# A change to a kernel

A Trainium2 kernel in raw Bass. Each change is traced through the code before it is run; then its result is given, and at the end why.

## The inputs

From the reference program:

~~~python
D_MODEL = 1024
BATCH = 1
SEQ = 1024
DEPTH = 1
GRID_W = 64
CTX_LEN = 256
EPS = 1e-6
HY_WIDTH = D_MODEL // 2
HY_ORDER = 2
SHORT_CONV = 3
FILT_BANDS = 8
FILT_EMB = 1 + 2 * FILT_BANDS
FILT_HIDDEN = 64
DECAY_TARGET = 1e-2
FAST_DECAY_PCT = 0.3
SLOW_DECAY_PCT = 1.5
NA_HEADS = 8
NA_HEAD_DIM = 64
NA_WIDTH = NA_HEADS * NA_HEAD_DIM
NA_WIN_H = 8
NA_WIN_W = 16
NA_COL_BLOCK = 16
NA_COL_BAND = 32
N_EXPERTS = 16
EC_CAPACITY = 2
D_FF_EXPERT = 2816
COL_Q = 3 * HY_WIDTH
COL_K = COL_Q + NA_WIDTH
COL_V = COL_K + NA_WIDTH
COL_G_HY = COL_V + NA_WIDTH
COL_G_NA = COL_G_HY + D_MODEL
P_IN = COL_G_NA + D_MODEL
kernel_name = 'hybrid_hyena_natten_ec_dit_block'
~~~

The reference program's inputs, by name, type and shape:

~~~text
x: float32 [1, 1024, 1024]
c: float32 [1, 1024]
ctx: float32 [1, 256, 1024]
c_ctx: float32 [1024]
w_mod: float32 [1, 1024, 6144]
b_mod: float32 [1, 6144]
norm1_g: float32 [1, 1024]
norm2_g: float32 [1, 1024]
w_in: float32 [1, 1024, 5120]
b_in: float32 [1, 5120]
hy_short_w: float32 [1, 3, 1536]
hy_short_b: float32 [1, 1536]
hy_skip: float32 [1, 2, 512]
filt_w1: float32 [1, 17, 64]
filt_b1: float32 [1, 64]
filt_w2: float32 [1, 64, 64]
filt_b2: float32 [1, 64]
filt_w3: float32 [1, 64, 2048]
filt_freq: float32 [1, 64]
na_rpb: float32 [1, 8, 15, 31]
w_branch_hy: float32 [1, 512, 1024]
w_branch_na: float32 [1, 512, 1024]
w_out: float32 [1, 1024, 1024]
w_router: float32 [1, 1024, 16]
w_gate: float32 [1, 16, 1024, 2816]
w_up: float32 [1, 16, 1024, 2816]
w_down: float32 [1, 16, 2816, 1024]
final_g: float32 [1024]
~~~

## The kernel

This version passes the check below. Parts that the changes do not touch are left out, as marked.

~~~python
import math
from contextlib import ExitStack
import numpy as np
import concourse.bass as bass
from concourse import mybir
F32 = mybir.dt.float32
F32R = mybir.dt.float32r
U32 = mybir.dt.uint32
ALU = mybir.AluOpType
ACT = mybir.ActivationFunctionType
AX_X = mybir.AxisListType.X
P = 128
T = 1024
D = 1024
CTX = 256
W = T + CTX
KD = D // P
TT = T // P
NT = W // P
EPS = 1e-6
HY = 512
HEADS, HD = 8, 64
GRID_W = 64
ROWS = T // GRID_W
WIN_H, WIN_W = 8, 16
E_N, CAP, FF = 16, 128, 2816
FC = 64
FEMB = 17
# ... lines 29 to 34 stand in the diff
    def __init__(self, eng, sem):
        self.eng, self.sem, self.done, self.turn = eng, sem, 0, 0
    def inc(self, ins):
        ins.then_inc(self.sem, 1)
        self.done += 1
    def wait(self, but=0):
        self.eng.wait_ge(self.sem, self.turn + self.done - but)
    def then_wait(self, ins):
        self.inc(ins)
        self.wait()
# ... lines 45 to 50 left out
class Maker:
    def __init__(self, nc, ctx, phase=""):
        self.nc, self.ctx, self.phase = nc, ctx, phase
    def sb(self, name, shape, dt=F32, side="left"):
        return self.ctx.enter_context(self.nc.sbuf_tensor(self.phase + name, shape, dt, side=side))
    def psum(self, name, shape):
        return self.ctx.enter_context(self.nc.psum_tensor(self.phase + name, shape, F32))
    def sem(self, name):
        return self.ctx.enter_context(self.nc.semaphore(name))
def inverse_root(dve, dt, act_sqrt, var, root, inv, tmp):
    act_sqrt()
    dt.then_wait(dve.reciprocal(inv, root))
    dt.then_wait(dve.tensor_tensor(tmp, var, inv, ALU.mult))
    dt.then_wait(dve.tensor_tensor(tmp, tmp, inv, ALU.mult))
# ... lines 65 to 72 stand in the diff
        w_mod = m.sb("w_mod", [P, 2, KD, 512])
# ... lines 74 to 80 stand in the diff
        inv = m.sb("inv", [P, NT])
        tmp = m.sb("tmp", [P, NT])
        scale_col = m.sb("scale_col", [P, 2, KD])
        shift_col = m.sb("shift_col", [P, 2, KD])
        h_full = m.sb("h_full", [P, 2, 512])
# ... lines 86 to 99 stand in the diff
        with nc.Block() as block:
            @block.sync
            def _(sp):
                for n, (name, lo, hi) in enumerate((("norm1_g", C_NORM1, C_BIN), ("b_in", C_BIN, C_SW),
                                                    ("hy_short_w", C_SW, C_SB), ("hy_short_b", C_SB, C_SKIP),
                                                    ("hy_skip", C_SKIP, N_PAR))):
                    sp.dma_start(par_rows[lo:hi, :], a[name]).then_inc(rows_in, 16)
# ... lines 107 to 144 stand in the diff
                    if n >= 4:
                        pe.wait_ge(full_ready, n - 3)
                    for t in range(nt):
                        mm = pe.transpose(ps_x[:, n % 4, t * P:(t + 1) * P],
                                          x_raw[:, t0 + t, k * P:(k + 1) * P], ident[:])
                    mm.then_inc(xt_done, 1)
            @block.scalar
# ... lines 152 to 164 stand in the diff
                    cols = slice(t0 * P, (t0 + nt) * P)
                    sc, sh = scale_col[:, j, k:k + 1], shift_col[:, j, k:k + 1]
                    act.wait_ge(xt_done, n + 1)
                    act.activation(h_hi[:, k, cols], ps_x[:, n % 4, 0:nt * P], ACT.Identity, bias=sh, scale=sc)
                    if n >= 2:
                        act.wait_ge(lo_done, n - 1)
                    act.activation(h_full[:, n % 2, 0:nt * P], ps_x[:, n % 4, 0:nt * P], ACT.Identity,
                                   bias=sh, scale=sc).then_inc(full_ready, 1)
# ... lines 173 to 187 stand in the diff
                dve.tensor_copy(shift_col[:], col[:, 0])
                for j in range(2):
# ... lines 190 to 201 stand in the diff
                    dve.wait_ge(full_ready, n + 1)
                    dve.tensor_tensor(h_lo[:, k, cols], h_full[:, n % 2, 0:nt * P], h_hi[:, k, cols].bitcast(F32),
                                      ALU.subtract).then_inc(lo_done, 1)
SEG_HY, SEG_Q, SEG_K, SEG_V, SEG_G = (0, 6), (6, 2), (8, 2), (10, 2), (12, 8)
N_UNITS = P_IN // UNIT
def project(nc, sems, a, keep, v_tok):
    h_hi, h_lo, par = keep["h_hi"], keep["h_lo"], keep["par"]
    with ExitStack() as ctx:
# ... lines 210 to 221 left out
        w_in = [sems(f"w_in{s}") for s in range(2)]
# ... lines 223 to 231 left out
        with nc.Block() as block:
            @block.sync
            def _(sp):
                src = a["w_in"].rearrange("(k p) (u n) -> u p k n", p=P, n=UNIT)
                u_d = a["u_d"].rearrange("(c p) t -> c p t", p=P)
                qk_d = a["qk_d"].rearrange("(c p) t -> c p t", p=P)
                g_d = a["g_d"].rearrange("(c p) t -> c p t", p=P)
                def load(u, s):
                    sp.wait_ge(lo_ready, u + 1)
                    sp.dma_start(w_raw[:, s], src[u]).then_inc(w_in[s], 16)
# ... lines 242 to 449 left out
T_ROWS = 14
T_MIN = -6
HALF = P // 2
CTX0 = 5 * P
def attend(nc, sems, a, keep, v_tok, na_t):
    ident = keep["ident"]
    with ExitStack() as ctx:
# ... lines 457 to 492 left out
        with nc.Block() as block:
            @block.sync
            def _(sp):
# ... lines 496 to 498 left out
                for g in range(HEADS):
# ... lines 500 to 509 left out
                    for half in range(2):
                        src = bass.AP(rpb.tensor, (g * 15 + 1 - half) * P + 1, [[1, GRID_W], [P, T_ROWS], [1, GRID_W]])
# ... lines 512 to 565 left out
            def _(act):
# ... lines 567 to 569 left out
                def high(hh, which):
                    dst, src, done = ((q_two, q_raw, q_high), (k_hi, k_raw, k_high))[which]
# ... lines 572 to 600 left out
            def _(dve):
# ... lines 602 to 616 left out
                def make_table(turn, hh):
# ... lines 618 to 620 left out
                    for part, first in ((slice(0, HALF), 0), (slice(HALF, P), 1)):
                        src = table[part, hh, first - WIN_H // 2 - T_MIN:first + WIN_H // 2 - T_MIN]
# ... lines 623 to 628 left out
                with dve.Fori(0, PAIRS) as j:
                    dt.enter(j, 6 + 4 * UNITS)
                    for s in range(STEPS + 1):
                        if s < UNITS:
# ... lines 633 to 639 left out
                            dt.then_wait(dve.tensor_tensor_reduce(score[:, n % 2, 0:w], ps_s[:, n % 2, 0:w],
                                                                 bias.rearrange("p r c -> p (r c)"), 1.0, -3.0e38,
                                                                 ALU.add, ALU.max, top[:, n % 2, 0:1]))
                            dve.tensor_scalar(top[:, n % 2, 2:3], top[:, n % 2, 0:1], top[:, n % 2, 1:2], -1.0,
                                              ALU.max, ALU.mult).then_inc(max_ready, 1)
# ... lines 645 to 653 left out
                        if s >= TT + 5:
# ... lines 655 to 657 left out
                            dve.tensor_scalar(na_t[:, j, i * P:(i + 1) * P], ps_o[:, f % 2, 0:P], 1.0, None,
                                              ALU.mult).then_inc(used, 1)
                        if 2 <= s <= UNITS + 1:
                            n, i = s - 2, (s - 2) % TT
                            f = f_unit(n)
                            dt.then_wait(dve.tensor_tensor(sums[:, n % 4, 2:3], sums[:, n % 4, 0:1],
                                                           sums[:, n % 4, 1:2], ALU.add))
                            dt.then_wait(dve.reciprocal(sums[:, n % 4, 3:4], sums[:, n % 4, 2:3]))
                            dve.wait_ge(filled, FILLS * j + f + 3)
                            dve.tensor_scalar(na[:, i, n // TT * HD:(n // TT + 1) * HD], ps_o[:, f % 2, 0:HD],
                                              sums[:, n % 4, 3:4], None, ALU.mult).then_inc(used, 1)
# ... lines 669 to 688 stand in the diff
        decay = m.sb("decay", [P, 2, 2, HALF_C])
        seg = m.sb("seg", [P, 2, 2, 2, HALF_C])
# ... lines 691 to 706 stand in the diff
        decay_in = [sems(f"decay_in{s}") for s in range(2)]
        gate_in = [sems(f"gate_in{s}") for s in range(2)]
        a_order = []
        for q in range(PASSES):
            for i in range(NB):
# ... lines 712 to 714 left out
        a_at = {what: n for n, what in enumerate(a_order)}
        PER_A = len(a_order) // PASSES
        def split(p):
            return p // 2, p % 2
# ... lines 719 to 734 stand in the diff
                            sp.dma_start(decay[:, i % 2], decays[i][:, :, h * HALF_C:(h + 1) * HALF_C]
                                         ).then_inc(decay_in[i % 2], 16)
                        if p >= 0:
                            o, h = split(p)
                            if NB * p + i >= 2:
# ... lines 740 to 761 stand in the diff
                        n = 2 * (NB * q + i) + s
                        if n >= 2:
                            pe.wait_ge(tap_used, n - 1)
                        for d in range(2):
                            at = (2 * d + o) * HY + h * HALF_C
                            mm = pe.matmul(ps_tap[:, s, d * HALF_C:(d + 1) * HALF_C],
# ... lines 768 to 774 stand in the diff
                    q = p + 1
                    for i in range(NB):
                        if q < PASSES:
                            pe.wait_ge(tap_used, 2 * (NB * q + i) + 2)
                            for pl in range(4):
                                to = bank(("seg", q, i, pl))
                                for s in range(2):
                                    mm = pe.matmul(to, dft[:, s, pl, :], seg[:, i % 2, s].rearrange("p d c -> p (d c)"),
                                                   start=(s == 0), stop=(s == 1))
                                mm.then_inc(a_done, 1)
                            if NB * q + i + 1 < NB * PASSES:
                                taps((NB * q + i + 1) // NB, (i + 1) % NB)
# ... lines 787 to 792 stand in the diff
                                    mm = pe.transpose(to[:, (2 * t + c) * P:(2 * t + c + 1) * P],
                                                      y_t[:, 2 * h + c, (2 * i + t) * P:(2 * i + t + 1) * P], ident[:])
                            mm.then_inc(a_done, 1)
                            if i % 2:
                                pe.wait_ge(a_used, a_at["turn", q, i] + 1)
                                for pl in range(4):
                                    to = bank(("input", q, i // 2, pl)).rearrange("p (b c) -> p b c", b=2)
                                    for s in range(2):
# ... lines 801 to 806 stand in the diff
                            if n >= 2:
                                pe.wait_ge(out_used, n - 1)
                            for c in range(2):
                                for pl in range(4):
                                    mm = pe.matmul(ps_out[:, i % 2, c * BLK:(c + 1) * BLK],
                                                   yf[:, i % 2, pl, c * P:(c + 1) * P], idft[:, pl, :],
                                                   start=(pl == 0), stop=(pl == 3))
# ... lines 814 to 825 stand in the diff
                        if q >= 2 and i == 0:
                            act.wait_ge(y_ready, NB * (q - 2) + NB)
                        out = win[:, h, :, i, what[3], :]
                    else:
                        out = uf[:, h, 2 * i:2 * i + 2, what[3], :]
                    act.wait_ge(a_done, n + 1)
                    act.activation(out, src, ACT.Copy).then_inc(a_used, 1)
            @block.vector
            def _(dve):
# ... lines 835 to 858 stand in the diff
                        before = NB * q + i - 2
                        dve.wait_ge(a_done, a_at["seg", before // NB, before % NB, 3] + 1)
                    for s in range(2):
                        dve.wait_ge(tap_done, 2 * (NB * q + i) + s + 1)
                        ins = dve.tensor_tensor(
                            seg[:, i % 2, s], ps_tap[:, s, :].rearrange("p (d c) -> p d c", d=2),
                            decay[:, i % 2, s, :].unsqueeze(1).broadcast_to([P, 2, HALF_C]), ALU.mult)
                        if i == 0 and s == 0:
                            dt.then_wait(ins)
                            ins = dve.memset(seg[0:1, 0, 0, 1, :], 0.0)
                        ins.then_inc(tap_used, 1)
                def products(p, i):
                    h, y = p % 2, yf[:, i % 2]
                    planes = "p (e r) c -> p e r c"
                    if NB * p + i >= 2:
                        dve.wait_ge(out_done, NB * p + i - 1)
                    for j in range(NB):
# ... lines 876 to 881 left out
                        else:
                            dt.wait(1)
                            dt.inc(dve.tensor_tensor(t1[:].rearrange(planes, e=2), re, u, ALU.mult))
                            dt.wait(1)
                            dt.inc(dve.tensor_tensor(t2[:].rearrange(planes, e=2), im, u, ALU.mult))
                            dt.wait(1)
                            dt.inc(dve.tensor_tensor(y, y, t1[:], ALU.add))
                            dt.wait(1)
                            dt.inc(dve.tensor_tensor(cross[:], cross[:], t2[:], ALU.add if i >= j else ALU.subtract))
                    dt.wait()
# ... lines 892 to 894 left out
                    dt.wait()
                    dve.sem_inc(y_ready, 1)
                def gated(p, i):
                    o, h = split(p)
                    dve.wait_ge(out_done, NB * p + i + 1)
                    dve.wait_ge(gate_in[i % 2], 16 * (NB // 2 * p + i // 2 + 1))
# ... lines 901 to 905 left out
                    dt.wait()
                    pair = y_t[:, 2 * h:2 * h + 2, i * BLK:(i + 1) * BLK]
                    dve.tensor_tensor(pair, pair, gate[:, i % 2], ALU.mult).then_inc(out_used, 1)
                for p in range(-1, PASSES):
                    q = p + 1
                    for i in range(NB):
                        if q < PASSES:
# ... lines 913 to 918 stand in the diff
                        h = q % 2
                        dve.wait_ge(a_used, PER_A * (q + 1))
                        for b in range(NB - 1, 0, -1):
                            new, old = (win[:, h, :, x].rearrange("p d (e r) c -> p d e r c", e=2) for x in (b, b - 1))
                            for e, (re, im) in enumerate(((ALU.subtract, ALU.add), (ALU.add, ALU.subtract))):
                                dt.inc(dve.tensor_tensor(new[:, :, e, 0], new[:, :, e, 0], old[:, :, e, 1], re))
                                dt.inc(dve.tensor_tensor(new[:, :, e, 1], new[:, :, e, 1], old[:, :, e, 0], im))
                            dt.wait()
# ... lines 927 to 929 left out
                        dt.wait()
                    if p >= 0:
                        gated(p, NB - 1)
def merge(nc, sems, a, y_t, na_t, m_t):
    with ExitStack() as ctx:
# ... lines 935 to 941 left out
        w_in = [sems(f"branch_in{s}") for s in range(2)]
# ... lines 943 to 945 left out
        with nc.Block() as block:
            @block.sync
            def _(sp):
                w = [a[n].rearrange("(k p) (d c) -> d p k c", p=P, c=P) for n in ("w_branch_hy", "w_branch_na")]
                g = a["g_d"].rearrange("(b d p) t -> b d p t", b=2, p=P)
                with sp.Fori(0, KD // 2) as i:
                    for s in range(2):
                        d = 2 * i + s
                        sp.wait_ge(bl_ready, d + 1)
                        for b in range(2):
                            sp.dma_start(b_raw[:, s, b], w[b][d]).then_inc(w_in[s], 16)
# ... lines 957 to 1025 left out
def project_out(nc, sems, a, keep, m_t, logits):
    ident = keep["ident"]
    with ExitStack() as ctx:
# ... lines 1029 to 1034 left out
        x_in = m.sb("x_in", [P, 2, D])
        x1 = m.sb("x1", [P, 2, D])
        h2 = m.sb("h2", [P, 2, D])
        h2_t = m.sb("h2_t", [P, KD, P])
        squares = gain_row
        stat = m.sb("stat", [P, 2, 5])
        ps_o = m.psum("ps_o", [P, 2, D])
        ps_h = m.psum("ps_h", [P, D])
        rows_in = sems("rows_in")
# ... lines 1044 to 1046 left out
        wo_hi, wo_lo, m_split, projected, x1_ready, squared, var_ready, rooted, normed, turned, copied, routed = (
# ... lines 1048 to 1050 left out
        with nc.Block() as block:
# ... lines 1052 to 1141 left out
            def _(dve):
# ... lines 1143 to 1154 left out
                def split(t, s):
                    src = m_t[:, :, bass.ds(t * P, P)] if not isinstance(t, int) else m_t[:, :, t * P:(t + 1) * P]
# ... lines 1157 to 1159 left out
                def residual(t, s, i):
# ... lines 1161 to 1166 left out
                    st = [stat[:, s, x:x + 1] for x in range(5)]
# ... lines 1168 to 1207 left out
def choose(nc, sems, a, keep, logits, raw, raw_in, gate_col, idx_col):
    ident = keep["ident"]
    with ExitStack() as ctx:
        m = Maker(nc, ctx, "choose_")
        lg = logits[:, 0:TT * E_N].rearrange("p (t e) -> p t e", e=E_N)
        top, total, inv = (m.sb(n, [P, TT]) for n in ("top", "total", "inv"))
# ... lines 1214 to 1264 left out
def experts(nc, sems, a, keep, raw, raw_in, gate_col, idx_col):
    ident = keep["ident"]
    with ExitStack() as ctx:
# ... lines 1268 to 1280 left out
        ps_x = m.psum("ps_x", [P, 512])
# ... lines 1282 to 1302 left out
        with nc.Block() as block:
            @block.sync
            def _(sp):
                sp.dma_start(g2_row[:], bass.AP(a["mod_d"].tensor, 5 * D, [[0, P], [1, D]])).then_inc(g2_in, 16)
# ... lines 1307 to 1317 left out
            def _(pool):
                h2, acc = a["h2_d"], a["acc_d"]
# ... lines 1320 to 1395 left out
            def _(act):
                act.sem_inc(silu_done, 2)
                def high_x(count):
                    half = count[1]
# ... lines 1400 to 1423 left out
            def _(dve):
# ... lines 1425 to 1438 left out
                with dve.Fori(0, E_N) as e:
# ... lines 1440 to 1460 left out
                    dve.scalar_tensor_tensor(out=y[:], in0=ps_y[:], scalar=gate_col[:, bass.ds(e, 1)], in1=g2_row[:],
                                             op0=ALU.mult, op1=ALU.mult).then_inc(y_ready, 1)
def last_norm(nc, sems, a, out):
    with ExitStack() as ctx:
        m = Maker(nc, ctx, "last_")
        x = m.sb("x", [P, TT, D])
# ... lines 1467 to 1482 stand in the diff
                    sp.dma_start(dst[t], o[:, t]).then_inc(stored, 16)
# ... lines 1484 to 1515 stand in the diff
                    n = Maker(nc, projection)
                    keep["h_hi"] = n.sb("h_hi", [P, KD, W], F32R)
                    keep["h_lo"] = n.sb("h_lo", [P, KD, W], F32R)
                    modulate_and_norm(nc, sems, a, keep)
                    v_tok = Maker(nc, values).sb("v_tok", [P, NT, 512], side="right")
                    project(nc, sems, a, keep, v_tok)
                n = Maker(nc, mixer)
                na_t = n.sb("na_t", [P, 4, T])
                attend(nc, sems, a, keep, v_tok, na_t)
            y_t = n.sb("y_t", [P, 4, T])
            hyena(nc, sems, a, keep, y_t)
# ... lines 1527 to 1529 left out
        with ExitStack() as routing:
            logits = Maker(nc, routing).psum("logits", [P, 512])
            with merged:
                project_out(nc, sems, a, keep, m_t, logits)
# ... lines 1534 to 1538 left out
            choose(nc, sems, a, keep, logits, raw, raw_in, gate_col, idx_col)
        experts(nc, sems, a, keep, raw, raw_in, gate_col, idx_col)
# ... lines 1541 to 1584 left out
~~~

## The check

Each version is built for the chip and then run in the instruction-level simulator with its race detector on. The run must end, and the outputs must be finite and agree with the reference within bounds. A version can fail by a data race, a semaphore race, a deadlock, NaN or inf, wrong values, a read of memory that it has not written, or a refusal by the build. The simulator fills memory that was never written with NaN and refuses most reads of bytes that still belong to an earlier tile. The race detector takes semaphore waits and drains, with what follows from them, as order. Queue order serves between TensorE's matmuls and transposes, except in the row-tile case below; on another engine it does not order a compute instruction's write after an earlier compute instruction's read, whatever the distance. It also counts as data races, when nothing orders them, two engines on one PSUM bank and 32-partition quadrant, reads included; two matmuls from different row tiles of one tiling mode into one bank and quadrant; and two Pool instructions in which different Q7 cores both read or both write the same 16 partitions, the cores being counted from each operand's start partition. A wait on an engine's compute instruction covers its earlier compute instructions. Most reads of SBUF or PSUM bytes last written under another tensor's name are refused, padding included.

## Change 1, to the kernel above

~~~diff
--- before.py
+++ after.py
@@ -29,6 +29,11 @@
 P_IN = 5 * D
 NEG = -1.0e30
 C_NORM1, C_BIN, C_SW, C_SB, C_SKIP, N_PAR = 0, 8, 48, 84, 96, 104
+TWO_PI_HI = 6.28125
+TWO_PI_LO = 2.0 * math.pi - TWO_PI_HI
+ROUND = 1.5 * 2.0 ** 23
+MOD_CHUNKS = 6 * D // 512
+MOD_EARLY = 2 * D // 512
 UNIT = 256
 CH_UNIT = UNIT // P
 class Tally:
@@ -65,8 +70,8 @@
     dt.then_wait(dve.tensor_scalar(tmp, tmp, -0.5, 1.5, ALU.mult, ALU.add))
     dt.then_wait(dve.tensor_tensor(inv, inv, tmp, ALU.mult))
 def modulate_and_norm(nc, sems, a, keep):
-    h_hi, h_lo, par, ident = keep["h_hi"], keep["h_lo"], keep["par"], keep["ident"]
-    NC = 6 * D // 512
+    h_hi, h_lo, par, ident, c_silu = keep["h_hi"], keep["h_lo"], keep["par"], keep["ident"], keep["c_silu"]
+    NC = MOD_EARLY
     with ExitStack() as ctx:
         m = Maker(nc, ctx, "norm_")
         x_raw = m.sb("x_raw", [P, NT, D])
@@ -74,7 +79,11 @@
         mod_row = m.sb("mod_row", [2, NC, 512])
         par_rows = m.sb("par_rows", [N_PAR, P])
         c_col = m.sb("c_col", [P, 2, KD])
-        c_silu = m.sb("c_silu", [P, KD, 2])
+        feats = m.sb("feats", [FEMB, T])
+        w1 = m.sb("w1", [FEMB, FC])
+        w2 = m.sb("w2", [FC, FC])
+        mlp_col = m.sb("mlp_col", [FC, 5])
+        arg, turns, hidden = (m.sb(n, [FC, T]) for n in ("arg", "turns", "hidden"))
         ss = m.sb("ss", [P, NT])
         var = m.sb("var", [P, NT])
         root = m.sb("root", [P, NT])
@@ -86,14 +95,16 @@
         ps_mod = m.psum("ps_mod", [P, 2, 512])
         ps_col = m.psum("ps_col", [P, 512])
         ps_x = m.psum("ps_x", [P, 4, 512])
-        rows_in, c_in, x_in, b_in = (sems(n) for n in ("par_rows_in", "c_in", "x_in", "b_mod_in"))
+        rows_in, c_in, b_in, mlp_in = (sems(n) for n in ("par_rows_in", "c_in", "b_mod_in", "mlp_in"))
+        x_in = [sems(f"x_in{n}") for n in range(3)]
+        mlp_ps, mlp_arg, mlp_sin = (sems(n) for n in ("mlp_ps", "mlp_arg", "mlp_sin"))
         w_in = [sems(f"w_mod_in{s}") for s in range(2)]
         silu_ready, mod_done, mod_row_ready = (
             sems(n) for n in ("silu_ready", "mod_done", "mod_row_ready"))
         par_done, col_done, dve_step, sq_done, root_done = (
             sems(n) for n in ("par_done", "col_done", "a_dve_step", "sq_done", "root_done"))
-        xn_ready, xt_done, full_ready, lo_done, mod_out = (
-            sems(n) for n in ("xn_ready", "xt_done", "full_ready", "h_lo_done", "mod_out"))
+        xn_ready, xt_done, full_ready, lo_done, hidden_out = (
+            sems(n) for n in ("xn_ready", "xt_done", "full_ready", "h_lo_done", "hidden_out"))
         cols_ready, var_ready = sems("cols_ready"), sems("var_ready")
         groups = [(0, 4, 0), (4, 4, 0), (8, 2, 1)]
         fills = [(k, g) for k in range(KD) for g in range(3)]
@@ -107,38 +118,53 @@
                 sp.dma_start(ident[:], a["ident"]).then_inc(rows_in, 16)
                 for j, name in enumerate(("c", "c_ctx")):
                     sp.dma_start(c_col[:, j, :], a[name].rearrange("(p k) -> p k", k=KD)).then_inc(c_in, 16)
-                    sp.dma_start(mod_row[j:j + 1, :, :], a["b_mod"].rearrange("(o n c) -> o n c", o=1, c=512)
+                    sp.dma_start(mod_row[j:j + 1, :, :], a["b_mod"].rearrange("(o n c) -> o n c", o=1, c=512)[:, 0:NC]
                                  ).then_inc(b_in, 16)
+                for dst, name in ((feats[:], "feats"), (w1[:], "filt_w1"), (w2[:], "filt_w2"),
+                                  (mlp_col[:, 0:3], "filt_cols")):
+                    sp.dma_start(dst, a[name]).then_inc(mlp_in, 16)
                 w_src = a["w_mod"].rearrange("(p k) (n c) -> n p k c", k=KD, c=512)
-                with sp.Fori(0, NC // 2) as i:
-                    for s in range(2):
-                        sp.wait_ge(mod_done, 2 * i + s + 1)
-                        sp.dma_start(w_mod[:, s], w_src[2 * i + s]).then_inc(w_in[s], 16)
-                sp.dma_start(x_raw[:, 0:TT, :], a["x"].rearrange("(t p) d -> p t d", p=P)).then_inc(x_in, 16)
-                sp.dma_start(x_raw[:, TT:NT, :], a["ctx"].rearrange("(t p) d -> p t d", p=P)).then_inc(x_in, 16)
-                sp.wait_ge(mod_row_ready, NC + 2)
-                sp.dma_start(a["mod_d"].rearrange("j (n c) -> j n c", c=512), mod_row[:]).then_inc(mod_out, 16)
-                sp.wait_ge(mod_out, 16)
+                x_src, ctx_src = (a[n].rearrange("(t p) d -> p t d", p=P) for n in ("x", "ctx"))
+                for n in range(NC):
+                    if n >= 2:
+                        sp.wait_ge(mod_done, n - 1)
+                    sp.dma_start(w_mod[:, n % 2], w_src[n]).then_inc(w_in[n % 2], 16)
+                    if n == 1:
+                        for t in range(0, TT, 4):
+                            sp.dma_start(x_raw[:, t:t + 4, :], x_src[:, t:t + 4, :]).then_inc(x_in[t // 4], 16)
+                        sp.dma_start(x_raw[:, TT:NT, :], ctx_src).then_inc(x_in[2], 16)
+                sp.wait_ge(mlp_sin, 2)
+                sp.dma_start(a["hidden_d"], hidden[:]).then_inc(hidden_out, 16)
+                sp.wait_ge(hidden_out, 16)
             @block.tensor
             def _(pe):
-                pe.sem_inc(mod_done, 2)
                 pe.wait_ge(rows_in, 6 * 16)
                 pe.transpose(ps_col[:, 0:N_PAR], par_rows[:], ident[0:N_PAR, 0:N_PAR]).then_inc(par_done, 1)
+                def mlp(w, src):
+                    for th in range(2):
+                        pe.matmul(ps_x[0:FC, th, :], w, src[:, th * 512:(th + 1) * 512], start=True, stop=True
+                                  ).then_inc(mlp_ps, 1)
+                pe.wait_ge(mlp_in, 4 * 16)
+                mlp(w1[:], feats)
                 pe.wait_ge(silu_ready, 1)
-                with pe.Fori(0, NC // 2) as i:
-                    for s in range(2):
-                        pe.wait_ge(w_in[s], 16 * i + 16)
-                        pe.wait_ge(mod_row_ready, 2 * i + s + 1)
-                        for k in range(KD):
-                            mm = pe.matmul(ps_mod[0:2, s, :], c_silu[:, k, :], w_mod[:, s, k, :],
-                                           start=(k == 0), stop=(k == KD - 1))
-                        mm.then_inc(mod_done, 1)
-                pe.wait_ge(mod_row_ready, NC + 2)
+                for n in range(NC):
+                    pe.wait_ge(w_in[n % 2], 16 * (n // 2) + 16)
+                    if n >= 2:
+                        pe.wait_ge(mod_row_ready, n - 1)
+                    for k in range(KD):
+                        mm = pe.matmul(ps_mod[0:2, n % 2, :], c_silu[:, k, :], w_mod[:, n % 2, k, :],
+                                       start=(k == 0), stop=(k == KD - 1))
+                    mm.then_inc(mod_done, 1)
+                    if n == 1:
+                        pe.wait_ge(mlp_sin, 1)
+                        mlp(w2[:], hidden)
+                pe.wait_ge(mod_row_ready, NC)
                 pe.wait_ge(cols_ready, 1)
                 flat = mod_row[:].rearrange("j n c -> j (n c)")
                 for k in range(2 * KD):
                     mm = pe.transpose(ps_col[:, 2 * k:2 * k + 2], flat[:, k * P:(k + 1) * P], ident[0:2, 0:2])
                 mm.then_inc(col_done, 1)
+                pe.wait_ge(mlp_arg, 2)
                 pe.wait_ge(xn_ready, NT)
                 for n, (k, g) in enumerate(fills):
                     t0, nt, _ = groups[g]
@@ -152,13 +178,18 @@
             def _(act):
                 act.wait_ge(c_in, 32)
                 act.activation(c_silu[:].rearrange("p k j -> p j k"), c_col[:], ACT.Silu).then_inc(silu_ready, 1)
-                act.wait_ge(x_in, 32)
+                act.wait_ge(mlp_arg, 1)
+                act.activation(hidden[:], arg[:], ACT.Sin).then_inc(mlp_sin, 1)
                 for t in range(NT):
+                    if t % 4 == 0:
+                        act.wait_ge(x_in[t // 4], 16)
                     if t:
                         act.wait_ge(sq_done, t)
                     act.activation(h_full[:].rearrange("p a b -> p (a b)"), x_raw[:, t, :], ACT.Square, accum_out=ss[:, t:t + 1]).then_inc(sq_done, 1)
                 act.wait_ge(var_ready, 1)
                 act.activation(root[:], var[:], ACT.Sqrt).then_inc(root_done, 1)
+                act.wait_ge(mlp_arg, 2)
+                act.activation(hidden[:], arg[:], ACT.Sin).then_inc(mlp_sin, 1)
                 act.wait_ge(cols_ready, 2)
                 for n, (k, g) in enumerate(fills):
                     t0, nt, j = groups[g]
@@ -173,15 +204,44 @@
             @block.vector
             def _(dve):
                 dt = Tally(dve, dve_step)
-                dve.sem_inc(mod_row_ready, 2)
                 dve.wait_ge(par_done, 1)
                 dve.tensor_copy(par[:], ps_col[:, 0:N_PAR]).then_inc(cols_ready, 1)
+                dve.wait_ge(mlp_in, 4 * 16)
+                for layer in range(2):
+                    dt.then_wait(dve.tensor_tensor(mlp_col[:, 3 + layer:4 + layer], mlp_col[:, 0:1],
+                                                   mlp_col[:, 1 + layer:2 + layer], ALU.mult))
+                def sine_argument(layer):
+                    for th in range(2):
+                        dve.wait_ge(mlp_ps, 2 * layer + th + 1)
+                        if layer:
+                            dve.wait_ge(mlp_sin, 1)
+                        dt.inc(dve.tensor_scalar(arg[:, th * 512:(th + 1) * 512], ps_x[0:FC, th, :], mlp_col[:, 0:1],
+                                                 mlp_col[:, 3 + layer:4 + layer], ALU.mult, ALU.add))
+                    dt.wait()
+                    dt.then_wait(dve.tensor_scalar(turns[:], arg[:], 1.0 / (2.0 * math.pi), ROUND, ALU.mult, ALU.add))
+                    dt.then_wait(dve.tensor_scalar(turns[:], turns[:], -ROUND, None, ALU.add))
+                    dt.then_wait(dve.scalar_tensor_tensor(out=arg[:], in0=turns[:], scalar=-TWO_PI_HI, in1=arg[:],
+                                                          op0=ALU.mult, op1=ALU.add))
+                    dt.then_wait(dve.scalar_tensor_tensor(out=arg[:], in0=turns[:], scalar=-TWO_PI_LO, in1=arg[:],
+                                                          op0=ALU.mult, op1=ALU.add))
+                    dve.tensor_scalar(arg[:], arg[:], 3.1415925, -3.1415925, ALU.min, ALU.max).then_inc(mlp_arg, 1)
+                def mod_rows(n):
+                    dve.wait_ge(mod_done, n + 1)
+                    dve.tensor_tensor(mod_row[:, n, :], ps_mod[0:2, n % 2, :], mod_row[:, n, :], ALU.add
+                                      ).then_inc(mod_row_ready, 1)
+                sine_argument(0)
                 dve.wait_ge(b_in, 32)
-                with dve.Fori(0, NC // 2) as i:
-                    for s in range(2):
-                        dve.wait_ge(mod_done, 2 * i + s + 3)
-                        dve.tensor_tensor(mod_row[:, 2 * i + s, :], ps_mod[0:2, s, :], mod_row[:, 2 * i + s, :],
-                                          ALU.add).then_inc(mod_row_ready, 1)
+                mod_rows(0)
+                mod_rows(1)
+                dve.wait_ge(sq_done, NT)
+                dve.tensor_scalar(var[:], ss[:], 1.0 / D, EPS, ALU.mult, ALU.add).then_inc(var_ready, 1)
+                inverse_root(dve, dt, lambda: dve.wait_ge(root_done, 1), var[:], root[:], inv[:], tmp[:])
+                sine_argument(1)
+                for t in range(NT):
+                    dve.tensor_scalar(x_raw[:, t, :], x_raw[:, t, :], inv[:, t:t + 1], None, ALU.mult
+                                      ).then_inc(xn_ready, 1)
+                    if t % 4 == 3:
+                        mod_rows(2 + t // 4)
                 dve.wait_ge(col_done, 1)
                 dve.wait_ge(cols_ready, 1)
                 col = ps_col[:, 0:4 * KD].rearrange("p (w k j) -> p w j k", w=2, j=2)
@@ -190,12 +250,6 @@
                     ins = dve.scalar_tensor_tensor(out=scale_col[:, j, :], in0=col[:, 1, j, :], scalar=1.0,
                                                    in1=par[:, C_NORM1:C_BIN], op0=ALU.add, op1=ALU.mult)
                 ins.then_inc(cols_ready, 1)
-                dve.wait_ge(sq_done, NT)
-                dve.tensor_scalar(var[:], ss[:], 1.0 / D, EPS, ALU.mult, ALU.add).then_inc(var_ready, 1)
-                inverse_root(dve, dt, lambda: dve.wait_ge(root_done, 1), var[:], root[:], inv[:], tmp[:])
-                for t in range(NT):
-                    dve.tensor_scalar(x_raw[:, t, :], x_raw[:, t, :], inv[:, t:t + 1], None, ALU.mult
-                                      ).then_inc(xn_ready, 1)
                 for n, (k, g) in enumerate(fills):
                     t0, nt, _ = groups[g]
                     cols = slice(t0 * P, (t0 + nt) * P)
@@ -669,20 +723,13 @@
                     dt.leave(PAIRS)
 BLK = 256
 NB = T // BLK
-TWO_PI_HI = 6.28125
-TWO_PI_LO = 2.0 * math.pi - TWO_PI_HI
-ROUND = 1.5 * 2.0 ** 23
 HALF_C = HY // 2
 PASSES = 4
 def hyena(nc, sems, a, keep, y_t):
-    par, ident = keep["par"], keep["ident"]
+    par, ident, c_silu = keep["par"], keep["ident"], keep["c_silu"]
     with ExitStack() as ctx:
         m = Maker(nc, ctx, "hyena_")
-        feats = m.sb("feats", [FEMB, T])
-        w1 = m.sb("w1", [FEMB, FC])
-        w2 = m.sb("w2", [FC, FC])
         w3 = m.sb("w3", [P, 4 * HY])
-        mlp_col = m.sb("mlp_col", [FC, 5])
         h2 = m.sb("h2", [P, T])
         dft = m.sb("dft", [P, 2, 4, P])
         idft = m.sb("idft", [P, 4, BLK])
@@ -691,16 +738,20 @@
         win = m.sb("win", [P, 2, 2, NB, 4, HALF_C])
         u_tok = m.sb("u_tok", [P, TT, HALF_C])
         uf = m.sb("uf", [P, 2, NB, 4, HALF_C])
-        arg, turns, h1 = (uf[0:FC, 1, x].rearrange("p a b -> p (a b)") for x in range(3))
         yf = m.sb("yf", [P, 2, 4, HALF_C])
         cross = m.sb("cross", [P, 4, HALF_C])
         t1, t2 = m.sb("t1", [P, 4, HALF_C]), m.sb("t2", [P, 4, HALF_C])
         gate = m.sb("gate", [P, 2, 2, BLK])
-        ps_a = m.psum("ps_a", [P, 4, 512])
+        w_mod = m.sb("w_mod", [P, KD // 2, 512])
+        mod_row = m.sb("mod_row", [2, 2, 512])
+        A_BANKS = 3
+        ps_a = m.psum("ps_a", [P, A_BANKS, 512])
+        ps_mod = m.psum("ps_mod", [P, 512])
         ps_tap = m.psum("ps_tap", [P, 2, 512])
         ps_out = m.psum("ps_out", [P, 2, 512])
-        consts_in, mlp_ps, mlp_arg, mlp_sin, v_in = (
-            sems(n) for n in ("hy_consts_in", "mlp_ps", "mlp_arg", "mlp_sin", "v_in"))
+        consts_in, v_in, w_mod_in, mod_done, mod_added, mod_out = (
+            sems(n) for n in ("hy_consts_in", "v_in", "mod_half_in", "mod_half_done", "mod_added", "mod_out"))
+        b_in = [sems(f"b_mod_in{s}") for s in range(2)]
         a_done, a_used, tap_done, tap_used, out_done, out_used, y_ready = (
             sems(n) for n in ("a_done", "a_used", "tap_done", "tap_used", "out_done", "out_used", "yf_ready"))
         step, padded = sems("d_dve_step"), sems("padded")
@@ -719,16 +770,30 @@
         with nc.Block() as block:
             @block.sync
             def _(sp):
-                for dst, name in ((feats[:], "feats"), (w1[:], "filt_w1"), (w2[:], "filt_w2"), (w3[0:FC, :], "filt_w3"),
-                                  (mlp_col[:, 0:3], "filt_cols"), (dft[:], "dft"), (idft[:], "idft")):
+                for dst, name in ((h2[0:FC, :], "hidden_d"), (w3[0:FC, :], "filt_w3"), (dft[:], "dft"), (idft[:], "idft")):
                     sp.dma_start(dst, a[name]).then_inc(consts_in, 16)
                 u_d = a["u_d"].rearrange("(o c p) t -> o p c t", c=4, p=P)
                 sp.dma_start(y_t[:], u_d[0]).then_inc(v_in, 16)
                 decays = a["decay"].rearrange("(b s p) c -> b p s c", s=2, p=P)
+                w_src = a["w_mod"].rearrange("(p h k) (n c) -> n h p k c", h=2, k=KD // 2, c=512)
+                mod_dst = a["mod_d"].rearrange("j (n c) -> n j c", c=512)
                 for p in range(-1, PASSES):
                     q = p + 1
                     for i in range(NB):
+                        step_n = NB * q + i
+                        chunk = MOD_EARLY + step_n // 2
+                        if 2 <= step_n <= NB * PASSES and step_n % 2 == 0:
+                            sp.wait_ge(mod_added, step_n // 2)
+                            sp.dma_start(mod_dst[chunk - 1], mod_row[:, (chunk - 1) % 2]).then_inc(mod_out, 16)
                         if q < PASSES:
+                            if step_n % 2 == 0:
+                                if step_n >= 4:
+                                    sp.wait_ge(mod_out, 16 * (step_n // 2))
+                                sp.dma_start(mod_row[:, chunk % 2], bass.AP(a["b_mod"].tensor, chunk * 512, [[0, 2], [1, 512]])
+                                             ).then_inc(b_in[chunk % 2], 16)
+                            if step_n:
+                                sp.wait_ge(mod_done, step_n)
+                            sp.dma_start(w_mod[:], w_src[chunk, step_n % 2]).then_inc(w_mod_in, 16)
                             h = q % 2
                             if NB * q + i >= 2:
                                 sp.wait_ge(tap_used, 2 * (NB * q + i) - 2)
@@ -740,22 +805,15 @@
                                 sp.wait_ge(out_used, NB * p + i - 1)
                             sp.dma_start(gate[:, i % 2], u_d[o + 1][:, 2 * h:2 * h + 2, i * BLK:(i + 1) * BLK]
                                          ).then_inc(gate_in[i % 2], 16)
+                sp.wait_ge(mod_out, 16 * (MOD_CHUNKS - MOD_EARLY))
             @block.tensor
             def _(pe):
-                pe.wait_ge(consts_in, 7 * 16)
-                for th in range(2):
-                    pe.matmul(ps_tap[0:FC, th, :], w1[:], feats[:, th * 512:(th + 1) * 512], start=True, stop=True
-                              ).then_inc(mlp_ps, 1)
-                pe.wait_ge(mlp_sin, 1)
-                for th in range(2):
-                    pe.matmul(ps_tap[0:FC, th, :], w2[:], h1[:, th * 512:(th + 1) * 512], start=True, stop=True
-                              ).then_inc(mlp_ps, 1)
-                pe.wait_ge(v_in, 16)
+                pe.wait_ge(consts_in, 4 * 16)
                 def bank(what):
                     n = a_at[what]
-                    if n >= 4:
-                        pe.wait_ge(a_used, n - 3)
-                    return ps_a[:, n % 4, :]
+                    if n >= A_BANKS:
+                        pe.wait_ge(a_used, n - A_BANKS + 1)
+                    return ps_a[:, n % A_BANKS, :]
                 def taps(q, i):
                     o, h = split(q)
                     for s in range(2):
@@ -768,7 +826,6 @@
                                            h2[:, (2 * i + s) * P:(2 * i + s + 1) * P],
                                            w3[:, at:at + HALF_C], start=True, stop=True)
                         mm.then_inc(tap_done, 1)
-                pe.wait_ge(mlp_sin, 2)
                 pe.wait_ge(padded, 1)
                 taps(0, 0)
                 for p in range(-1, PASSES):
@@ -787,6 +844,8 @@
                             o, h = split(q)
                             if o and i == 0:
                                 pe.wait_ge(out_used, NB * (q - 2) + NB)
+                            if q == 0 and i == 0:
+                                pe.wait_ge(v_in, 16)
                             to = bank(("turn", q, i))
                             for t in range(2):
                                 for c in range(2):
@@ -801,6 +860,14 @@
                                         mm = pe.matmul(to, dft[:, s, pl, :], u_tok[:, 2 * i - 2 + s:2 * i + 2:2, :],
                                                        start=(s == 0), stop=(s == 1))
                                     mm.then_inc(a_done, 1)
+                            half = i % 2
+                            pe.wait_ge(w_mod_in, 16 * (NB * q + i) + 16)
+                            if half == 0 and NB * q + i:
+                                pe.wait_ge(mod_added, (NB * q + i) // 2)
+                            for k in range(KD // 2):
+                                mm = pe.matmul(ps_mod[0:2, :], c_silu[:, half * KD // 2 + k, :], w_mod[:, k, :],
+                                               start=(half == 0 and k == 0), stop=(half == 1 and k == KD // 2 - 1))
+                            mm.then_inc(mod_done, 1)
                         if p >= 0:
                             n = NB * p + i
                             pe.wait_ge(y_ready, n + 1)
@@ -814,12 +881,9 @@
                             mm.then_inc(out_done, 1)
             @block.scalar
             def _(act):
-                for layer, h in enumerate((h1, h2[0:FC, :])):
-                    act.wait_ge(mlp_arg, layer + 1)
-                    act.activation(h, arg, ACT.Sin).then_inc(mlp_sin, 1)
                 for n, what in enumerate(a_order):
                     kind, q, i = what[0:3]
-                    h, src = q % 2, ps_a[:, n % 4, :].rearrange("p (x c) -> p x c", x=2)
+                    h, src = q % 2, ps_a[:, n % A_BANKS, :].rearrange("p (x c) -> p x c", x=2)
                     if kind == "turn":
                         out = u_tok[:, 2 * i:2 * i + 2, :]
                     elif kind == "seg":
@@ -835,24 +899,6 @@
                 dt = Tally(dve, step)
                 dve.memset(w3[FC:P, :], 0.0)
                 dve.memset(h2[FC:P, :], 0.0).then_inc(padded, 1)
-                dve.wait_ge(consts_in, 7 * 16)
-                for layer in range(2):
-                    dt.then_wait(dve.tensor_tensor(mlp_col[:, 3 + layer:4 + layer], mlp_col[:, 0:1],
-                                                   mlp_col[:, 1 + layer:2 + layer], ALU.mult))
-                for layer in range(2):
-                    for th in range(2):
-                        dve.wait_ge(mlp_ps, 2 * layer + th + 1)
-                        dt.inc(dve.tensor_scalar(arg[:, th * 512:(th + 1) * 512], ps_tap[0:FC, th, :], mlp_col[:, 0:1],
-                                                 mlp_col[:, 3 + layer:4 + layer], ALU.mult, ALU.add))
-                    dt.wait()
-                    dt.then_wait(dve.tensor_scalar(turns, arg, 1.0 / (2.0 * math.pi), ROUND, ALU.mult, ALU.add))
-                    dt.then_wait(dve.tensor_scalar(turns, turns, -ROUND, None, ALU.add))
-                    dt.then_wait(dve.scalar_tensor_tensor(out=arg, in0=turns, scalar=-TWO_PI_HI, in1=arg,
-                                                          op0=ALU.mult, op1=ALU.add))
-                    dt.then_wait(dve.scalar_tensor_tensor(out=arg, in0=turns, scalar=-TWO_PI_LO, in1=arg,
-                                                          op0=ALU.mult, op1=ALU.add))
-                    dve.tensor_scalar(arg, arg, 3.1415925, -3.1415925, ALU.min, ALU.max).then_inc(mlp_arg, 1)
-                    dve.wait_ge(mlp_sin, layer + 1)
                 def decayed(q, i):
                     dve.wait_ge(decay_in[i % 2], 16 * (NB // 2 * q + i // 2 + 1))
                     if NB * q + i >= 2:
@@ -913,6 +959,13 @@
                             decayed(q, i)
                         if p >= 0:
                             products(p, i)
+                        if q < PASSES and i % 2:
+                            n = (NB * q + i) // 2
+                            dve.wait_ge(mod_done, 2 * n + 2)
+                            dve.wait_ge(b_in[n % 2], 16 * (n // 2) + 16)
+                            row = mod_row[:, (MOD_EARLY + n) % 2]
+                            dve.tensor_tensor(row, ps_mod[0:2, :], row, ALU.add).then_inc(mod_added, 1)
+                        if p >= 0:
                             if i:
                                 gated(p, i - 1)
                     if q < PASSES:
@@ -1467,16 +1520,18 @@
         o = m.sb("o", [P, TT, D])
         gain = m.sb("gain", [P, D])
         squares = m.sb("squares", [P, D])
-        stat = m.sb("stat", [P, TT, 5])
-        x_in = [sems(f"acc_in{t}") for t in range(TT)]
+        ss, var, root, inv, tmp = (m.sb(n, [P, TT]) for n in ("ss", "var", "root", "inv", "tmp"))
+        GROUP = TT // 2
+        x_in = [sems(f"acc_in{g}") for g in range(2)]
         gain_in, squared, var_ready, rooted, step, out_ready, stored = (
             sems(n) for n in ("gain_in", "h_squared", "h_var_ready", "h_rooted", "h_dve_step", "out_ready", "out_stored"))
         with nc.Block() as block:
             @block.sync
             def _(sp):
-                src, dst = a["acc_d"].rearrange("(t p) d -> t p d", p=P), out[0].rearrange("(t p) d -> t p d", p=P)
-                for t in range(TT):
-                    sp.dma_start(x[:, t], src[t]).then_inc(x_in[t], 16)
+                src, dst = a["acc_d"].rearrange("(t p) d -> p t d", p=P), out[0].rearrange("(t p) d -> t p d", p=P)
+                for g in range(2):
+                    for t in range(g * GROUP, (g + 1) * GROUP, 2):
+                        sp.dma_start(x[:, t:t + 2], src[:, t:t + 2]).then_inc(x_in[g], 16)
                 sp.dma_start(gain[:], bass.AP(a["final_g"].tensor, 0, [[0, P], [1, D]])).then_inc(gain_in, 16)
                 for t in range(TT):
                     sp.wait_ge(out_ready, t + 1)
@@ -1484,32 +1539,37 @@
                 sp.wait_ge(stored, 16 * TT)
             @block.scalar
             def _(act):
-                for t in range(TT):
-                    act.wait_ge(x_in[t], 16)
-                    if t:
-                        act.wait_ge(squared, t)
-                    act.activation(squares[:], x[:, t], ACT.Square, accum_out=stat[:, t, 0:1]).then_inc(squared, 1)
-                    act.wait_ge(var_ready, t + 1)
-                    act.activation(stat[:, t, 2:3], stat[:, t, 1:2], ACT.Sqrt).then_inc(rooted, 1)
+                for g in range(2):
+                    tiles = slice(g * GROUP, (g + 1) * GROUP)
+                    act.wait_ge(x_in[g], 16 * GROUP // 2)
+                    for t in range(g * GROUP, (g + 1) * GROUP):
+                        if t:
+                            act.wait_ge(squared, t)
+                        act.activation(squares[:], x[:, t], ACT.Square, accum_out=ss[:, t:t + 1]).then_inc(squared, 1)
+                    act.wait_ge(var_ready, g + 1)
+                    act.activation(root[:, tiles], var[:, tiles], ACT.Sqrt).then_inc(rooted, 1)
             @block.vector
             def _(dve):
                 dt = Tally(dve, step)
-                dve.wait_ge(gain_in, 16)
-                for t in range(TT):
-                    st = [stat[:, t, i:i + 1] for i in range(5)]
-                    dve.wait_ge(squared, t + 1)
-                    dve.tensor_scalar(st[1], st[0], 1.0 / D, EPS, ALU.mult, ALU.add).then_inc(var_ready, 1)
-                    inverse_root(dve, dt, lambda: dve.wait_ge(rooted, t + 1), st[1], st[2], st[3], st[4])
-                    dve.scalar_tensor_tensor(out=o[:, t], in0=x[:, t], scalar=st[3], in1=gain[:], op0=ALU.mult,
-                                             op1=ALU.mult).then_inc(out_ready, 1)
+                for g in range(2):
+                    tiles = slice(g * GROUP, (g + 1) * GROUP)
+                    dve.wait_ge(squared, (g + 1) * GROUP)
+                    dve.tensor_scalar(var[:, tiles], ss[:, tiles], 1.0 / D, EPS, ALU.mult, ALU.add).then_inc(var_ready, 1)
+                    inverse_root(dve, dt, lambda: dve.wait_ge(rooted, g + 1), var[:, tiles], root[:, tiles],
+                                 inv[:, tiles], tmp[:, tiles])
+                    dve.wait_ge(gain_in, 16)
+                    for t in range(g * GROUP, (g + 1) * GROUP):
+                        dve.scalar_tensor_tensor(out=o[:, t], in0=x[:, t], scalar=inv[:, t:t + 1], in1=gain[:],
+                                                 op0=ALU.mult, op1=ALU.mult).then_inc(out_ready, 1)
 def program(nc, a, out):
     with ExitStack() as ctx:
         m = Maker(nc, ctx)
         sems = m.sem
-        for name, shape in (("mod_d", (2, 6 * D)), ("u_d", (3 * HY, T)), ("qk_d", (2 * HY, W)), ("g_d", (2 * D, T)),
+        for name, shape in (("mod_d", (2, 6 * D)), ("hidden_d", (FC, T)), ("u_d", (3 * HY, T)), ("qk_d", (2 * HY, W)), ("g_d", (2 * D, T)),
                             ("acc_d", (T, D)), ("h2_d", (T, D))):
             a[name] = nc.dram_tensor(name, shape, F32, kind="Internal").ap()
-        keep = {"ident": m.sb("identity", [P, P]), "par": m.sb("par", [P, N_PAR])}
+        keep = {"ident": m.sb("identity", [P, P]), "par": m.sb("par", [P, N_PAR]),
+                "c_silu": m.sb("c_silu", [P, KD, 2])}
         with ExitStack() as mixer:
             with ExitStack() as values:
                 with ExitStack() as projection:
~~~

### Trace

1. Hunks in order.
- Constants: TWO_PI/ROUND move up; MOD_CHUNKS = 12, MOD_EARLY = 4.
- Norm set-up: NC falls from 12 to 4, `c_silu` moves to `keep`, and the filter-MLP buffers `feats, w1, w2, mlp_col, arg, turns, hidden` arrive. `x_in` becomes three semaphores; mlp semaphores and `hidden_out` are new.
- Norm SP/PE/ACT/DVE: loops unrolled, MLP interleaved, `hidden` stored to `hidden_d`, the `mod_d` store removed.
- Hyena: MLP removed, `h2` loaded from `hidden_d`. `ps_a` goes from 4 banks to 3, and `ps_mod`, `w_mod`, `mod_row` compute chunks 4..11 in sixteen halves.
- last_norm: statistics in two groups of four tiles.
- program: `hidden_d` and `c_silu` allocated.

2. Space.
- Norm, bytes per partition: x_raw 40960, w_mod 32768, mod_row 8192, feats 4096, w1+w2 512, arg/turns/hidden 12288, h_full 4096, par_rows 512, h_hi+h_lo 81920. That is 185344 plus under 2 KiB of small items.
- Hyena: w3 8192, h2 4096, dft 4096, idft 4096, decay 4096, seg 8192 (32768); win 65536 (98304); u_tok 8192, uf 32768 (139264); yf 8192, cross 4096, t1+t2 8192, gate 4096 (163840); w_mod 8192, mod_row 4096 (176128). na_t and y_t add 32768 (208896); identity 512, par 416, c_silu 64 give 209888. The Trainium skill's SBUF page leaves 224 − 16, about 208 KiB, so about 2,900 bytes remain.
- `v_tok` is gone by then, since `values` exits before `y_t`. PSUM in hyena: 3+1+2+2 = 8 banks; in norm 2+1+4 = 7.

3. Does norm start? PE waits `rows_in` 96 (five parameter loads plus ident), transposes, waits `mlp_in` 64 (four loads), and writes ps_x banks 0 and 1 at partitions 0..63. DVE copies par, waits the same 64, makes columns 3 and 4, then `mlp_ps` 1 and 2, and ends with `mlp_arg` 1. ACT does Silu, then the first Sin: `mlp_sin` 1. PE runs n = 0, 1 on w_in[0], w_in[1] without needing `mod_row_ready`, then waits `mlp_sin` 1 and issues layer two. No circle.

4. Are `arg`, `ps_x` and `hidden` reused safely? Layer two writes ps_x after `mlp_sin` 1, which follows `mlp_arg` 1, hence both DVE reads. DVE rewrites `arg` only past `dve.wait_ge(mlp_sin, 1)`. The second Sin overwrites `hidden` after `mlp_arg` 2, reached through `mlp_ps` 3 and 4, so both PE reads are over. Transposes into ps_x follow `pe.wait_ge(mlp_arg, 2)`. SP stores after `mlp_sin` 2 and waits `hidden_out` 16. Every reuse has its own chain of waits.

5. Does the middle of norm stall? DVE does mod_rows 0 and 1, then waits `sq_done` 10. x loads are issued at n == 1 before any SP wait; ACT takes x_in[0], [1], [2] at t = 0, 4, 8, each getting one 16. After the root, `sine_argument(1)` has its matmuls. PE n = 2 needs w_in[0] 32, whose load waits `mod_done` 1, and `mod_row_ready` 1; n = 3 needs 2. DVE takes rows 2 and 3 at t = 3 and 7 of 10, giving `mod_row_ready` 4, which PE awaits before the sixteen transposes of flat columns 0..2047. DVE then waits `col_done`. ACT has done Sqrt and the second Sin before `cols_ready` 2. The in-place x_raw scale is behind `sq_done` 10, and `inv` behind `then_wait`.

6. Removed waits in hyena. DVE's wait on the constants is gone; are constants read there? DVE writes only partitions 64..127 of w3 and h2, while the loads write 0..63, and PE waits both `consts_in` 64 and `padded` 1. PE's `v_in` wait moves to just before the first y_t transpose; DVE reaches y_t in `gated` through `out_done`, later than that. `h2[0:FC]` comes from `hidden_d`, complete in the earlier block.

7. Arithmetic of the split modulation. `(p h k)` gives row 8p+4h+k; `half * KD // 2 + k` is 4·half+k, matching c_silu's `(p k)`. `start` is set only on half 0, k 0; half 1 continues. Could another `first_mm` clear the bits? The Trainium skill's PSUM page says it clears its bank and quadrants; ps_mod has a bank to itself. DVE reads after `mod_done` 2n+2, and the next half 0 waits `mod_added`.

8. SP counts. Step 0: bias of chunk 4 to slot 0, half 0. Step 1: `mod_done` 1, then half 1 into the single w_mod. Step 2: `mod_added` 1, store chunk 4, bias 5 to slot 1, `mod_done` 2. Step 4: `mod_added` 2, store 5, wait `mod_out` 32 with two stores issued, then bias 6 to slot 0. Step 14 stores chunk 10; step 16 stores 11 (chunk 12 − 1); eight stores meet the final 128. Two stores may share `mod_out` in flight, but each wait asks for the full sum. DVE's b_in target 16·(n//2)+16 matches one load per slot per two chunks.

9. Deadlock question: SP now waits on PE and DVE before decay loads. Step 1's decay needs `mod_done` 1, which PE reaches after segs of block 0 and taps(0,1); these need `tap_used` 2, from decay 0. At p = 0, i = 1 (step 5): SP waits `mod_done` 5, issued by PE before its `y_ready` wait. DVE does decayed(1,1), products, then the add on `mod_done` 6. PE gives that after `tap_used` 12, again before `y_ready`. SP's gate wait at step 5 is `out_used` 0 in effect (none). For pass p, SP's gate waits at i = 1, 2, 3 want out_used 4p, 4p+1, 4p+2, produced at the end of p−1 and at DVE i = 1, 2. The add at i = 1 needs SP only past the gate of i = 0 (4p−1); the add at i = 3 only past that of i = 2. At step 4q+2 SP wants `mod_added` 2q+1, made at DVE i = 1. The cycle stays open.

10. Three ps_a banks: `a_used` ≥ n−2 before bank n%3; ACT uses the same modulus. The fourth seg plane needs ACT to have emptied the first; ACT's extra wait, `y_ready` NB·(q−2)+NB, belongs to the previous loop pass, already passed by PE. No new wait closes on itself.

11. Modulation operands. DVE `tensor_tensor(row, ps_mod[0:2], row)` has one PSUM input. The bias broadcast source has a step of 0 only on the read side. Chunks 0..3 of mod_d are no longer stored; the printed reader starts at 5·D, while other readers are left out. Semaphore names such as `x_in0` may recur in left-out lines, which cannot be settled here.

12. last_norm: two pair loads per group, wait 16·4//2 = 32, a full sum. ACT squares four, waits `var_ready` g+1, then Sqrt. DVE waits `squared` 4 and 8, and the lambda runs at once with the current g. `gain_in` precedes its first use. SP stores t after `out_ready` t+1.

13. Forecast: no fault follows from the printed lines. The riskiest new access is the single-buffered w_mod overwrite, closed by `sp.wait_ge(mod_done, step_n)`. What remains is the margin of about 2,900 bytes and the unseen readers and names. A pass is expected.

Verdict before the run: it passes the check (chance of passing: 84 in 100).

### Result

The version passed the check.

## Why change 1 passed

A near version failed with a semaphore race:

~~~text
SemaphoreRace: SP (I-4275) waits for semaphore $165 mod_out >= 16, which can be met by SP (I-4262) (incremented it to 16) and also by SP (I-4273) (incremented it to 32): on hardware the wait may pass after either.
~~~

From that version to this one:

~~~diff
--- before.py
+++ after.py
@@ -789,5 +789,5 @@
                             if step_n % 2 == 0:
                                 if step_n >= 4:
-                                    sp.wait_ge(mod_out, 16 * (step_n // 2 - 1))
+                                    sp.wait_ge(mod_out, 16 * (step_n // 2))
                                 sp.dma_start(mod_row[:, chunk % 2], bass.AP(a["b_mod"].tensor, chunk * 512, [[0, 2], [1, 512]])
                                              ).then_inc(b_in[chunk % 2], 16)
~~~

The place most easily broken is the shared semaphore `mod_out` on the SP queue.

By the wait of step 4, two stores feed it: chunk 4 at step 2 and chunk 5 at step 4. The step-4 store is issued before the `if step_n >= 4` test, so both may be in flight at the wait. This version waits `16 * (step_n // 2)`: 32 at step 4 and 112 at step 14, each equal to all the stores issued by then. The last line waits 128 for eight. A full sum can be met in one way alone.

The near version subtracted one, giving 16 at step 4. That counts the one store that last read `mod_row` slot 0, which the chunk-6 bias is about to overwrite. The message says 16 can be met by I-4262 or I-4273: likely the step-2 and step-4 stores, with I-4275 the wait.

The rule comes from the message, and the Trainium skill's DMA page agrees: two DMAs in flight on one semaphore can fill a count before the earlier one has landed. On a chip, the wait could then pass while the older row is still being stored; not run.

Elsewhere `sp.wait_ge(mod_done, step_n)` guards the single `w_mod`, and `mod_added` guards `ps_mod`.

The trace in hindsight. Step 8 decided it: "wait `mod_out` 32 with two stores issued" and "each wait asks for the full sum". Its counts hold: stores at even steps 2 to 16 make eight, 8 × 16 = 128.

Step 13 named the `w_mod` overwrite as the riskiest access; the near run shows that the `mod_out` count was at least as tight. Step 2's sums recount to 185344 and 209888, leaving about 2,900.

Step 11 rested on left-out lines: other readers of `mod_d`, and semaphore names. The pass settles both for the build and the simulator, along with the space margin and the cycles tested in step 9.

To carry over. When a change lets several DMAs in flight increment one semaphore, count the DMAs issued before each wait and check that the wait asks for their full sum, or that each increment it leaves out is ordered after the wait or after those it counts, even where the data needs just the oldest.
